# A change to a kernel

A Trainium2 kernel in raw Bass for eight cores. Each change is traced through the code before it is run; then its result is given, and at the end why.

## The inputs

From the reference program:

~~~python
D_MODEL = 2048
BATCH = 1
SEQ = 512
DEPTH = 1
CONV_WIDTH = D_MODEL // 2
CONV_K = 3
MLSTM_WIDTH = D_MODEL - CONV_WIDTH
MLSTM_HEADS = 4
MLSTM_V = MLSTM_WIDTH // MLSTM_HEADS
MLSTM_QK = MLSTM_V // 2
MLSTM_CHUNK = 64
N_GATE_COLS = 2 * 2 * MLSTM_HEADS
IN_SIZES = [CONV_WIDTH, CONV_WIDTH, CONV_WIDTH,
            MLSTM_HEADS * MLSTM_QK, MLSTM_HEADS * MLSTM_QK,
            MLSTM_WIDTH, MLSTM_WIDTH, N_GATE_COLS]
IN_COLS = sum(IN_SIZES)
PEER_HEADS = 8
N_KEYS = 128
N_EXPERTS = N_KEYS * N_KEYS
PEER_TOPK = 16
PEER_KEY_DIM = 256
PEER_BLOCK = 128
LN_EPS = 1e-5
ALPHA = (2 * DEPTH) ** 0.25
BETA = (8 * DEPTH) ** -0.25
kernel_name = 'hybrid_conv_mlstm_peer_deepnorm_adaln'
_drawn_inputs = setup_inputs
def setup_inputs(seed: int = 0) -> dict:
    key = jax.random.key(seed)
    ks = jax.random.split(key, 20)
    D = D_MODEL
    nrm = lambda k, shape, std: jax.random.normal(k, shape, jnp.float32) * std
    f_bias = jnp.linspace(3.0, 6.0, MLSTM_HEADS)
    gate_offset = jnp.tile(jnp.stack([jnp.zeros(MLSTM_HEADS), f_bias])[None], (2, 1, 1)).reshape(N_GATE_COLS)
    b_in = nrm(ks[5], (DEPTH, IN_COLS), 0.02).at[:, -N_GATE_COLS:].add(gate_offset)
    return {
        'x': nrm(ks[0], (BATCH, SEQ, D), 1.0),
        'c': nrm(ks[1], (BATCH, D), 1.0),
        'w_ada': nrm(ks[2], (DEPTH, D, 6 * D), D ** -0.5),
        'b_ada': nrm(ks[3], (DEPTH, 6 * D), 0.02),
        'w_in': nrm(ks[4], (DEPTH, D, IN_COLS), D ** -0.5),
        'b_in': b_in,
        'conv_w': nrm(ks[6], (DEPTH, CONV_K, CONV_WIDTH), CONV_K ** -0.5),
        'conv_b': nrm(ks[7], (DEPTH, CONV_WIDTH), 0.02),
        'mlstm_norm_w': 1.0 + nrm(ks[8], (DEPTH, MLSTM_WIDTH), 0.02),
        'w_out': nrm(ks[9], (DEPTH, D, D), BETA * D ** -0.5),
        'ln1_w': 1.0 + nrm(ks[10], (DEPTH, D), 0.02),
        'ln1_b': nrm(ks[11], (DEPTH, D), 0.02),
        'peer_wq': nrm(ks[12], (DEPTH, D, PEER_HEADS * PEER_KEY_DIM), D ** -0.5),
        'peer_subkeys': nrm(ks[13], (DEPTH, PEER_HEADS, 2, N_KEYS, PEER_KEY_DIM // 2), (PEER_KEY_DIM // 2) ** -0.5),
        'peer_u': nrm(ks[14], (DEPTH, N_EXPERTS, D), D ** -0.5),
        'peer_v': nrm(ks[15], (DEPTH, N_EXPERTS, D), BETA),
        'ln2_w': 1.0 + nrm(ks[16], (DEPTH, D), 0.02),
        'ln2_b': nrm(ks[17], (DEPTH, D), 0.02),
    }
def setup_inputs(seed=0):
    import zlib
    import numpy as np
    out = dict(_drawn_inputs(seed))
    spreads = {}
    factors = {'conv_b': 3.76, 'mlstm_norm_w': 6.079, 'ln2_w': 2.894, 'ln2_b': 2.826}
    for name, (base, spread) in spreads.items():
        noise = np.random.default_rng([zlib.crc32(name.encode()), seed]).standard_normal(out[name].shape)
        drawn = base * np.exp(spread * noise) if base else spread * noise
        out[name] = __import__('jax').numpy.asarray(drawn.astype(out[name].dtype))
    for name, factor in factors.items():
        out[name] = (out[name] * factor).astype(out[name].dtype)
    return out
~~~

## The kernel

This version passes the check below. Parts that the changes do not touch are left out, as marked.

~~~python
from contextlib import ExitStack
import numpy as np
import concourse.bass as bass
from concourse import mybir
ALU = mybir.AluOpType
ACT = mybir.ActivationFunctionType
F32 = mybir.dt.float32
U32 = mybir.dt.uint32
AX_X = mybir.AxisListType.X
NCORES = 8
P = 128
T, D = 512, 2048
OWN = T // NCORES
F = D // 2
HALO, UOWN = OWN + 2, OWN + 32
NT, KD = T // P, D // P
CH = 512
NC = D // CH
HEADS, DK, DV = 4, 128, 256
HT = HEADS * OWN
PH, TOPK, NK = 8, 16, 128
NE = NK * NK
LN_EPS = 1e-5
ALPHA = 2.0 ** 0.25
LOWEST = float(np.finfo(np.float32).min)
KB = 1024
SH1, SC1, G1, SH2, SC2, G2 = range(6)
GB_COL, GC_COL, HIN_COL, Q_COL, K_COL, V_COL, O_COL, GATE_COL = 0, 1024, 2048, 3072, 3584, 4096, 5120, 6144
QUERY_PAIRS = {"wqA": (0, 2), "wqB": (1, 3)}
PARTS = 4
PART_K = KD // PARTS
def chunk_loads(*chunks):
    return [(c, q) for c in chunks for q in range(PARTS)]
def pair_loads(*chunks):
    return [(c, q) for q in range(PARTS) for c in chunks]
ADA = ("sc1", "sh1", "g1", "sc2", "sh2", "g2")
ADA_V = {"sc1": SC1, "sh1": SH1, "g1": G1, "sc2": SC2, "sh2": SH2, "g2": G2}
def ada_loads(v, first=0, last=KD):
    return [(v, k) for k in range(first, last)]
def quad_loads(*chunks):
    return [(c, q) for q in range(PARTS) for c in chunks]
EARLY = 4
BUSY = 8
G2_FIRST = 8
def g1_pieces(i):
    return EARLY + i * (KD - EARLY) // (KD // 2), EARLY + (i + 1) * (KD - EARLY) // (KD // 2)
def key_loads():
    return [load for i in range(KD // 2) for load in ([("kt", i // 2)] if i % 2 == 0 else []) + ada_loads("g1", *g1_pieces(i))]
LOADS = (ada_loads("sc1") + ada_loads("sh1") + ada_loads("g1", 0, EARLY) + chunk_loads("q0") + key_loads() + ada_loads("sc2") + pair_loads("o0", "o1")
         + ada_loads("sh2") + pair_loads("v0", "v1") + quad_loads("hin0", "hin1", "gc0", "gc1") + pair_loads("gb0", "gb1")
         + pair_loads("out0", "out2") + pair_loads("out1", "out3") + pair_loads("wq0", "wq2") + pair_loads("wq1", "wq3")
         + ada_loads("g2", 0, G2_FIRST))
LOAD = {name: n for n, name in enumerate(LOADS)}
SLOTS = 14
JOINS = {0: list(range(8)), LOAD[("hin0", 0)]: [8, 9, 10, 11], LOAD[("gb0", 0)]: [12, 13]}
HOT_SLOTS = (12, 13)
def ring():
    order, slot = [], []
    for n in range(len(LOADS)):
        order = JOINS.get(n, []) + order
        slot.append(order[0])
        order = order[1:] + order[:1]
    return slot
SLOT = ring()
USE = [SLOT[:n].count(SLOT[n]) for n in range(len(LOADS))]
LAST_USE = [max(n for n in range(len(LOADS)) if SLOT[n] == s) for s in range(SLOTS)]
ENDS = {"o0": "o", "o1": "o", "hin0": "hl", "hin1": "hl", "gc0": "hl", "gc1": "hl", "v0": "hv1", "v1": "hv1", "gb0": "gb", "gb1": "gb", "out0": "outA", "out2": "outA",
        "out1": "outB", "out3": "outB", "wq0": "wqA", "wq2": "wqA", "wq1": "wqB", "wq3": "wqB"}
IN_CHUNKS = {"q0": Q_COL, "o0": O_COL, "o1": O_COL + CH, "v0": V_COL, "v1": V_COL + CH, "hin0": HIN_COL,
             "hin1": HIN_COL + CH, "gc0": GC_COL, "gc1": GC_COL + CH, "gb0": GB_COL, "gb1": GB_COL + CH}
BIASED = ["q0", "o0", "o1", "hin0", "hin1", "gc0", "gc1", "gb0", "gb1"]
JOBS = ([f"xt{k}" for k in range(KD)] + [f"halo{i}" for i in range(3)] + ["sc1", "sh1", "q0", "gates", "qt", "gsum"]
        + [f"g{i}" for i in range(KD // 2)] + ["cols", "s0", "sel", "own_m", "own_e", "s1", "den", "o"]
        + [f"pu{i}" for i in range(KD // 2)] + ["hv0", "hv1", "g1r0", "g1r1", "hin", "gc", "hl", "sc2r0", "sc2r1",
                                                "sh2r0", "sh2r1", "ln1w0", "ln1w1", "ln1b0", "ln1b1", "gb", "ct", "ht",
                                                "gbt", "yt", "outA", "outB", "fold_z1", "fold_x1", "ut0", "ut1",
                                                "wqA", "qtA", "keyA", "ln2w0", "ln2w1", "ln2b0", "ln2b1",
                                                "wqB", "qtB", "keyB"])
BANK = {name: n % 7 for n, name in enumerate(JOBS)}
GROUP, LOOK = 8, 4
BANK |= {"ids": 0, "m": 5, "base": 6, "slots": 6, "wt": 2, "g2r0": 0, "g2r1": 1, "y0": 5, "y1": 6, "fold_z2": 0}
BANK |= {f"ht{i}": 1 + i % 4 for i in range(OWN // LOOK)}
BANK |= {f"look{i}": i % 5 for i in range(OWN // LOOK)}
BANK |= {f"w{i}": (3 + i) % 5 for i in range(OWN // GROUP)}
ADA_BANK = 7
JOBS += (["ids"] + [f"ht{i}" for i in range(OWN // LOOK)] + ["m", "base"] + [f"look{i}" for i in range(OWN // LOOK)]
         + ["slots", "wt"] + [f"w{i}" for i in range(OWN // GROUP)] + ["g2r0", "g2r1", "y0", "y1", "fold_z2"])
JOB = {name: n for n, name in enumerate(JOBS)}
assert len(JOB) == len(JOBS)
BANK_USES = {name: sum(BANK[other] == BANK[name] for other in JOBS[:JOB[name]]) for name in JOBS}
PICKS = PH // 2 * TOPK
CHUNKS = PICKS
BATCH = 16
G2_AMONG, G2_LATE = 52, 12
GATHERS = []
for pick in range(PICKS):
    if pick >= G2_AMONG and pick % 2 == 0 and G2_FIRST + (pick - G2_AMONG) // 2 < G2_LATE:
        GATHERS.append(("g2", G2_FIRST + (pick - G2_AMONG) // 2))
    GATHERS.append(("u", pick))
GATHERS += [("g2", k) for k in range(G2_LATE, KD)]
CHUNK_ORDER = [sum((n >> b & 1) << 5 - b for b in range(6)) for n in range(CHUNKS)]
GATHERS += [("v", c) for c in CHUNK_ORDER]
GATHER = {name: n for n, name in enumerate(GATHERS)}
G_SLOTS = 12
AT_RANK, AT_LOOK, AT_PLACE, AT_HOT, AT_INDEX = 31, 33, 41, 43, 52
LOOK_ORDER = list(range(12, 16)) + list(range(12))
ROW_CHUNK = 8
ROUND = float(2 ** 23)
class Order:
    def __init__(self, eng, sem):
        self.eng, self.sem, self.n = eng, sem, 0
    def mark(self, ins):
        ins.then_inc(self.sem, 1)
        self.n += 1
    def settle(self):
        self.eng.wait_ge(self.sem, self.n)
    def link(self, ins):
        self.mark(ins)
        self.settle()
def build_layer():
    nc = bass.Bass("TRN2", target_bir_lowering=False)
    def dram(name, shape, dt=F32):
        return nc.dram_tensor(name, shape, dt, kind="ExternalInput").ap()
    x_nat = dram("x_nat", [P, NT, D])
    x_halo_d = dram("x_halo", [HALO, D])
    valid_d = dram("valid", [P, 1])
    first_d = dram("first", [P, 1])
    c_d = dram("c", [P, KD])
    ada_d = dram("w_ada", [6, KD, P, D])
    b_ada_d = dram("b_ada", [NC, 6, CH])
    in_d = dram("w_in", [len(IN_CHUNKS), PARTS, P, PART_K, CH])
    kt_d = dram("w_kt", [PARTS, P, HEADS, CH])
    wg_d = dram("w_gate", [P, KD, 32])
    b_own_d = dram("b_own", [len(BIASED), CH])
    b_v_d = dram("b_v", [1, HEADS * DV])
    b_k_d = dram("b_k", [DK, HEADS])
    b_gate_d = dram("b_gate", [16, 1])
    conv_w_d = dram("conv_w", [P, 3, 8])
    conv_b_d = dram("conv_b", [P, 8])
    norm_d = dram("norm_w", [HEADS * DV])
    out_w_d = dram("w_out", [NC, PARTS, P, PART_K, CH])
    wq_d = dram("w_q", [NC, PARTS, P, PART_K, CH])
    sk_d = dram("subkeys", [P, 2 * PH, NK])
    ln_d = dram("ln", [NC, 4, CH])
    pu_d = dram("peer_u", [NE, D])
    pv_d = dram("peer_v", [NE, D])
    out_d = nc.dram_tensor("out", [OWN, D], F32, kind="ExternalOutput").ap()
    with ExitStack() as ctx:
        def at(name, shape, offset, dt=F32):
            return nc.alloc_sbuf_tensor_at(name, shape, dt, offset=offset)
        def sem(name):
            return ctx.enter_context(nc.semaphore(name))
        base = (nc.sbuf_base + 31) // 32 * 32
        XN, UT, GT, PR, V = base + 64 * KB, base + 96 * KB, base + 128 * KB, base + 144 * KB, base + 152 * KB
        slot_at = [base + 8 * KB * i for i in range(8)] + [XN + 8 * KB * i for i in range(4)] + [UT, UT + 8 * KB]
        slots = [at(f"slot{s}", [P, PART_K, CH], slot_at[s]) for s in range(SLOTS)]
        slots_ada = [at(f"slot_ada{s}", [P, D], slot_at[s]) for s in range(SLOTS)]
        xn = at("xn", [P, NT, D], XN)
        u_t = at("u_t", [P, KD, T], UT)
        pu_t = at("pu_t", [P, KD, HT], UT)
        og, conv = at("og", [P, CH], UT + 16 * KB), at("conv", [P, 8, OWN], UT + 18 * KB)
        hin, ch, hl = (at(n, [P, CH], UT + (20 + 2 * i) * KB) for i, n in enumerate(("hin", "ch", "hl")))
        hl_t = at("hl_t", [P, 4, 2, 2], UT + 26 * KB)
        gb, tap = at("gb", [P, CH], UT + 28 * KB), at("tap", [P, 8, OWN], UT + 30 * KB)
        u2_t, q_tok2 = at("u2_t", [P, KD, OWN], UT + 16 * KB), at("q_tok2", [P, 2, CH], UT + 20 * KB)
        q_t2, scores = at("q_t2", [P, 2, 4, P], UT + 24 * KB), at("scores", [P, 4, 2, NK], UT + 28 * KB)
        g_t = at("g_t", [P, KD, HT], GT)
        y_t = at("y_t", [P, KD, OWN], GT)
        hm = at("hm", [P, 2, DV], GT + 8 * KB)
        ch_t = at("ch_t", [P, 8, HALO], GT + 12 * KB)
        pick_at = [GT]
        def scratch(name, shape, dt=F32):
            t = at(name, shape, pick_at[0], dt)
            n = 4
            for m in shape[1:]:
                n *= m
            pick_at[0] += (n + 31) // 32 * 32
            return t
        ws2 = scratch("ws2", [P, 2, NK])
        top_s, top_i, top_f = scratch("top_s", [P, 2, TOPK]), scratch("top_i", [P, 2, TOPK], U32), scratch("top_f", [P, 2, TOPK])
# ... lines 181 to 192 left out
        chosen, junk = at("chosen", [P, NK], GT), at("junk", [P, LOOK, NK], hot_at)
        assert pick_at[0] <= GT + 8 * KB, pick_at[0] - GT
        hot = [at(f"hot{i}", [P, BATCH, NK], a) for i, a in enumerate((PR, GT + 8 * KB, slot_at[HOT_SLOTS[0]], slot_at[HOT_SLOTS[1]]))]
        hot_t = [hot[2], hot[3]] + [at(f"hot_t{i}", [P, BATCH, NK], UT + (16 + 8 * i) * KB) for i in range(2)]
        hot_e = [at(f"hot_e{i}", [P, GROUP, NK], UT + (16 + 4 * i) * KB) for i in range(4)]
# ... lines 198 to 201 left out
        def small(name, shape, dt=F32):
            t = at(name, shape, dedupe_at[0], dt)
            n = 4
            for m in shape[1:]:
                n *= m
            dedupe_at[0] += (n + 31) // 32 * 32
            return t
        split = small("split", [P, 3, P])
        minus_id = small("minus_id", [P, 2, OWN])
        rank, e_t = small("rank", [P, NK]), small("e_t", [P, OWN])
        rank_t, minus_p, c_t, w_t = (small(n, [P, OWN]) for n in ("rank_t", "minus_p", "c_t", "w_t"))
        base_rank = small("base_rank", [P, 1])
        assert dedupe_at[0] <= V + 40 * KB
        bits = at("bits", [P, 2, OWN], cand_at, U32)
        index_f, index = at("index_f", [P, 3, CHUNKS], cand_at), at("index", [P, CHUNKS], hot_at, U32)
        p_w = at("p_w", [P, NT, 2, HT], PR)
        own_rows16 = at("own_rows16", [16, 16, OWN], PR)
        wg, gate_part = at("wg", [P, KD, 32], PR), at("gate_part", [P, T], PR + 2 * KB)
        norm_row = at("norm_row", [P, 2 * DV], PR)
        b_v = at("b_v_row", [1, HEADS * DV], PR + 4 * KB)
        sk_t = at("sk_t", [P, 2 * PH, NK], PR)
        mods = at("mods", [P, 7, CH], V)
# ... lines 224 to 226 left out
        q_tok = at("q_tok", [P, CH // 2], GT + 14 * KB)
        gate_t = at("gate_t", [HEADS, 4, T], V + 16 * KB)
        g_m, g_b = at("g_m", [HEADS, 2, T], V + 24 * KB), at("g_b", [HEADS, 2, T], V + 28 * KB)
        m_own, em_own = at("m_own", [P, 2, HT], V + 24 * KB), at("em_own", [P, 2, HT], V + 26 * KB)
        r_den, n_den = at("r_den", [P, 2, HT], V + 28 * KB), at("n_den", [P, 2, HT], V + 30 * KB)
# ... lines 232 to 239 left out
        def const(name, shape, dt=F32):
            t = at(name, shape, const_at[0], dt)
            n = 4
            for m in shape[1:]:
                n *= m
            const_at[0] += (n + 31) // 32 * 32
            return t
        ident, ones = const("ident", [P, P]), const("ones", [P, P])
        fold, fold_diff, pair = const("fold", [P, P]), const("fold_diff", [P, P]), const("pair", [P, OWN])
        mask = const("mask_sb", [P, NT, 2, OWN])
        iota, earlier = const("iota", [P, NK]), const("earlier", [P, P])
        b_own = const("b_own_sb", [len(BIASED), CH])
        u_own = const("u_own", [P, KD, UOWN])
        q_t = const("q_t", [P, HEADS, OWN])
        cols = const("cols", [P, NT, 3, 2, HEADS])
        cond, c_raw = const("cond", [P, KD]), const("c_raw", [P, KD])
        sc1_c, sh1_c = const("sc1_c", [P, KD]), const("sh1_c", [P, KD])
        conv_w, conv_b = const("conv_w_sb", [P, 3, 8]), const("conv_b_sb", [P, 8])
        first = const("first_sb", [P, 1])
        valid, b_k, b_gate = const("valid_sb", [P, 1]), const("b_k_sb", [P, HEADS]), const("b_gate_sb", [P, 1])
        stat, mv, rstd = const("stat", [P, 5, 4, 6]), const("mv", [P, 5, 2]), const("rstd", [P, 5])
        shift, folded = const("shift", [P, 5]), const("folded", [P, 3])
        assert const_at[0] <= nc.sbuf_usable_end, (const_at[0], nc.sbuf_usable_end)
        gather_after = sorted(LAST_USE[n] for n in range(SLOTS) if n not in HOT_SLOTS)
        gather_at = [slot_at[SLOT[n]] for n in gather_after]
        assert len(gather_at) == G_SLOTS
        gathered = [at(f"gathered{i}", [P, D], gather_at[i]) for i in range(G_SLOTS)]
        ps = ctx.enter_context(nc.psum_tensor("ps", [P, 8, CH], F32))
        def bank(name):
            return ps[:, BANK[name], :]
        x_in = [sem(f"x_in{n}") for n in range(NT)]
        halo_in, x_own_kept = sem("halo_in"), sem("x_own_kept")
        small_in, b_gate_in = sem("small_in"), sem("b_gate_in")
        c_in = sem("c_in")
        slot_in = [sem(f"slot_in{s}") for s in range(SLOTS)]
        slot_free = [sem(f"slot_free{s}") for s in range(SLOTS)]
        ada_done = sem("ada_done")
        mods_in = sem("mods_in")
        norm_in, bv_in, sk_in = (sem(n) for n in ("norm_in", "bv_in", "sk_in"))
        ln_kept = sem("ln_kept")
        const_made = sem("const_made")
        pool_order, dve_order, act_order = sem("pool_order"), sem("dve_order"), sem("act_order")
        job_done = sem("job_done")
        bank_free = [sem(f"bank_free{b}") for b in range(8)]
        c_sigd, cond_made = sem("c_sigd"), sem("cond_made")
        sqrt_asked, sqrt_made = sem("sqrt_asked"), sem("sqrt_made")
        norm_asked, xn_made, halo_made, xt_kept, halo_kept = (sem(n) for n in (
            "norm_asked", "xn_made", "halo_made", "xt_kept", "halo_kept"))
        row_made = sem("row_made")
        row_kept = {v: sem(f"row_kept_{v}") for v in ADA[2:]}
        mod_cols, ut_made, uo_made = sem("mod_cols"), sem("ut_made"), sem("uo_made")
        mods_clear, gate_part_kept, hot_made = sem("mods_clear"), sem("gate_part_kept"), sem("hot_made")
# ... lines 292 to 301 left out
            "u2_made", "u2_doubled", "ut2_kept", "q2_kept", "qt2_kept"))
        fold_asked = sem("fold_asked")
        sc_kept = sem("sc_kept")
        gexp_asked, gexp_made, picked = (sem(n) for n in ("gexp_asked", "gexp_made", "picked"))
        gathered_in = [sem(f"gathered_in{i}") for i in range(G_SLOTS)]
        summed, late_added = sem("summed"), sem("late_added")
        dotted = sem("dotted")
        split_made, hot1_made, hot2_made, m_added = (sem(n) for n in ("split_made", "hot1_made", "hot2_made", "m_added"))
        hot_t_kept, counted, rank_made, looked, slot_made = (sem(n) for n in (
            "hot_t_kept", "counted", "rank_made", "looked", "slot_made"))
        hot_p_made, hot_e_made, hot_e_used, index_made = (sem(n) for n in (
            "hot_p_made", "hot_e_made", "hot_e_used", "index_made"))
        acted, wgt_split, hot_w_made, w_kept = (sem(n) for n in ("acted", "wgt_split", "hot_w_made", "w_kept"))
        out_made, out_sent = sem("out_made"), sem("out_sent")
        block = ctx.enter_context(nc.Block())
        def load_src(name):
            chunk, q = name
            if chunk in ADA:
                return ada_d[ADA_V[chunk], q]
            if chunk == "kt":
                return kt_d[q]
            if chunk in IN_CHUNKS:
                return in_d[list(IN_CHUNKS).index(chunk), q]
            return (out_w_d if chunk.startswith("out") else wq_d)[int(chunk[-1]), q]
        def await_used(eng, n):
            chunk, q = LOADS[n]
            if chunk in ADA and q == KD - 1:
                eng.wait_ge(ada_done, ADA.index(chunk) + 1)
            elif chunk == "kt":
                eng.wait_ge(job_done, JOB[f"g{2 * q + 1}"] + 1)
            elif chunk not in ADA and q == PARTS - 1:
                eng.wait_ge(job_done, JOB[ENDS.get(chunk, chunk)] + 1)
            else:
                eng.wait_ge(slot_free[SLOT[n]], sum(1 for m in range(n + 1) if SLOT[m] == SLOT[n] and frees(m)))
        def frees(n):
            chunk, q = LOADS[n]
            return chunk != "kt" and q < (KD if chunk in ADA else PARTS) - 1
        @block.sync
        def _(sp):
            for n in range(NT):
                sp.dma_start(xn[:, n, :], x_nat[:, n, :]).then_inc(x_in[n], 16)
            sp.dma_start(x_halo[:, :], x_halo_d).then_inc(halo_in, 16)
            for n, name in enumerate(LOADS):
                s = SLOT[n]
                before = [m for m in range(n) if SLOT[m] == s]
                if before:
                    await_used(sp, before[-1])
                elif s >= 8:
                    sp.wait_ge(job_done, JOB["pu7" if s < 12 else "hv1"] + 1)
                dst = slots[s][:, :, :]
                sp.dma_start(dst.rearrange("p k c -> p (k c)") if name[0] in ADA else dst, load_src(name)
                             ).then_inc(slot_in[s], 16)
            for i in range(2):
                sp.wait_ge(out_made, i + 1)
                sp.dma_start(out_d[:, i * CH:(i + 1) * CH], z2[0:OWN, i * CH:(i + 1) * CH]).then_inc(out_sent, 16)
            sp.wait_ge(out_sent, 64)
        @block.gpsimd
        def _(pool):
            order = Order(pool, pool_order)
            order.mark(pool.memset(ident[:, :], 0.0))
            order.mark(pool.memset(ones[:, :], 1.0))
            order.mark(pool.memset(mods[:, :, :], 0.0))
            order.mark(pool.memset(u_own[:, :, HALO:UOWN], 0.0))
            order.mark(pool.memset(cond_pad[:, :, :], 0.0))
            order.mark(pool.memset(gate_sum[:, :], 0.0))
            order.mark(pool.memset(b_gate[:, :], 0.0))
            order.mark(pool.memset(fold[:, :], 0.0))
            order.mark(pool.memset(earlier[:, :], 0.0))
            order.settle()
            pool.sem_inc(mods_clear, 1)
            for c in range(NC):
                order.link(pool.affine_select(out=gate_sum[:, :].rearrange("p (g m) -> p g m", m=32)[:, :, 0:HEADS],
                                              in_=gate_sum[:, :].rearrange("p (g m) -> p g m", m=32)[:, :, 0:HEADS],
                                              compare_op=ALU.not_equal, fill=1.0, base=-32 * c,
                                              pattern=[[-HEADS, 4], [-1, HEADS]], channel_multiplier=1))
            order.mark(pool.affine_select(out=ident[:, :], in_=ident[:, :], compare_op=ALU.not_equal, fill=1.0,
                                          base=0, pattern=[[-1, P]], channel_multiplier=1))
# ... lines 379 to 394 left out
            for g in range(4):
                pool.dma_start(b_gate[32 * g:32 * g + HEADS, :], b_gate_d[HEADS * g:HEADS * (g + 1), :]
                               ).then_inc(b_gate_in, 16)
            waited = 0
            last_expert = pool.to_reg(NE - 1)
            for n, (table, j) in enumerate(GATHERS):
                s = n % G_SLOTS
                if n < G_SLOTS:
                    await_used(pool, gather_after[n])
                elif GATHERS[n - G_SLOTS][0] == "u":
                    pool.wait_ge(dotted, GATHERS[n - G_SLOTS][1] + 1)
                elif GATHERS[n - G_SLOTS][0] == "g2":
                    k = GATHERS[n - G_SLOTS][1]
                    pool.wait_ge(ada_done, len(ADA)) if k == KD - 1 else pool.wait_ge(late_added, k - G2_FIRST + 1)
                else:
                    pool.wait_ge(summed, CHUNK_ORDER.index(GATHERS[n - G_SLOTS][1]) + 1)
                if table == "u" and j // TOPK + 1 > waited:
                    waited = j // TOPK + 1
                    pool.wait_ge(picked, waited)
                if table == "u":
                    pool.indirect_dma_start(gathered[s][:, :], None, pu_d[:, :],
                                            bass.IndirectOffsetOnAxis(ap=expert[:, j:j + 1], axis=0)
                                            ).then_inc(gathered_in[s], 16)
                elif table == "g2":
                    pool.dma_start(gathered[s][:, :], ada_d[G2, j]).then_inc(gathered_in[s], 16)
                else:
                    if j == CHUNK_ORDER[0]:
                        pool.wait_ge(index_made, 1)
                    pool.indirect_dma_start(gathered[s][:, :], None, pv_d[:, :],
                                            bass.IndirectOffsetOnAxis(ap=index[:, j:j + 1], axis=0),
                                            bounds_check=last_expert, oob_is_err=False).then_inc(gathered_in[s], 16)
        @block.scalar
        def _(act):
            order = Order(act, act_order)
            act.dma_start(c_raw[:, :], c_d).then_inc(c_in, 16)
            for dst, src in ((wg[:, :, :], wg_d), (first[:, :], first_d), (b_own[:, :], b_own_d), (b_k[:, :], b_k_d),
                             (conv_w[:, :, :], conv_w_d), (conv_b[:, :], conv_b_d), (valid[:, :], valid_d)):
                act.dma_start(dst, src).then_inc(small_in, 16)
            act.wait_ge(mods_clear, 1)
            for c in range(NC):
                act.dma_start(mods[32 * c:32 * c + 1, 0:6, :], b_ada_d[c:c + 1]).then_inc(mods_in, 16)
                act.dma_start(mods[32 * c:32 * c + 4, 6, :], ln_d[c]).then_inc(mods_in, 16)
            def ready(name):
                act.wait_ge(job_done, JOB[name] + 1)
            def copied(name, sem_kept, dst, src, func=ACT.Copy, **more):
                ready(name)
                order.link(act.activation(dst, src, func, **more))
                act.sem_inc(bank_free[BANK[name]], 1)
                act.sem_inc(sem_kept, 1)
            def root(n, width, rows=P):
                act.wait_ge(sqrt_asked, n)
                act.activation(rstd[0:rows, 0:width], rstd[0:rows, 0:width], ACT.Sqrt).then_inc(sqrt_made, 1)
# ... lines 447 to 474 left out
            for i in range(KD // 2):
# ... lines 476 to 481 left out
                if i == 5:
                    act.wait_ge(gate_step, 2)
                    act.activation(g_b[:, :, :], g_b[:, :, :], ACT.Exp, scale=-1.0).then_inc(gate_act, 1)
            for name, dst in (("own_m", m_own), ("own_e", em_own)):
                copied(name, own_kept, dst[:, :, :], bank(name).rearrange("p (d n) -> p d n", d=2))
            act.wait_ge(d_made, 1)
            act.activation(p_w[:, :, :, :], p_w[:, :, :, :], ACT.Exp, scale=-1.0).then_inc(e_made, 1)
# ... lines 489 to 503 left out
            def kept_row(name, sem_kept, row, func=ACT.Copy, **more):
                for j in range(2):
                    copied(f"{name}{j}", sem_kept, row[:, j * CH:(j + 1) * CH], bank(f"{name}{j}"), func, **more)
# ... lines 507 to 535 left out
            for i, a in enumerate("AB"):
# ... lines 537 to 543 left out
                for h in (2 * i, 2 * i + 1):
                    act.wait_ge(gexp_asked, h + 1)
                    act.activation(gate[:, h, :], best_s[:, :], ACT.Exp, bias=neg_max[:, h:h + 1],
                                   accum_out=g_sum[:, h:h + 1]).then_inc(gexp_made, 1)
            def one_hot(dst, minus, first, n, sem_made):
                for t in range(n):
                    order.mark(act.activation(dst[:, t, :], iota[:, :], ACT.Abs, bias=minus[:, first + t:first + t + 1]))
                order.settle()
                order.link(act.activation(dst[:, :, :], dst[:, :, :], ACT.Relu, scale=-1.0, bias=1.0))
                act.sem_inc(sem_made, 1)
# ... lines 554 to 591 left out
        def _(dve):
            order = Order(dve, dve_order)
            def ready(name):
                dve.wait_ge(job_done, JOB[name] + 1)
            def root(n, width, rows=P):
                order.settle()
                dve.tensor_scalar(rstd[0:rows, 0:width], mv[0:rows, 0:width, 1], LN_EPS, None, ALU.add
                                  ).then_inc(sqrt_asked, 1)
                dve.wait_ge(sqrt_made, n)
                order.link(dve.reciprocal(rstd[0:rows, 0:width], rstd[0:rows, 0:width]))
            def ada_row(v):
                dve.wait_ge(mods_in, 16 * 2 * NC)
                dve.wait_ge(ada_done, ADA.index(v) + 1)
                row = mods[:, ADA.index(v), :]
                dve.tensor_tensor(row, ps[:, ADA_BANK, :], row, ALU.add).then_inc(row_made, 1)
            def folded_root(n, asked):
                order.settle()
                dve.sem_inc(fold_asked, 1)
                ready(asked)
                order.link(dve.tensor_copy(folded[:, :], bank(asked)[:, 0:3]))
                dve.sem_inc(bank_free[BANK[asked]], 1)
                order.link(dve.scalar_tensor_tensor(mv[:, 0, 1:2], folded[:, 2:3], folded[:, 2:3], folded[:, 1:2],
                                                    ALU.mult, ALU.add))
                root(n, 1)
            def row_stats(z, n, rows=P):
                for q in range(NC):
                    order.mark(dve.bn_stats(stat[0:rows, n, q, :], z[:, q * CH:(q + 1) * CH]))
                order.settle()
                order.mark(dve.bn_aggr(mv[0:rows, n, :], stat[0:rows, n, :, :]))
# ... lines 621 to 634 left out
            def column(name):
                return bank(name)[:, 0:KD].rearrange("p (b c) -> p c b", c=NC)
# ... lines 637 to 657 left out
            dve.tensor_tensor(q_bk[:, :].rearrange("p (h t) -> p h t", t=OWN), q_t[:, :, :],
                              b_k[:, :].unsqueeze(2).to_broadcast([P, HEADS, OWN]), ALU.mult).then_inc(qbk_made, 1)
            ready("gsum")
            for g in range(4):
# ... lines 662 to 843 left out
            def take_dot(j):
                n = GATHER[("u", j)]
                s = n % G_SLOTS
                dve.wait_ge(gathered_in[s], 16 * (n // G_SLOTS + 1))
                dve.scalar_tensor_tensor(gathered[s][:, :], gathered[s][:, :], 1.0, u2_twice[:, :], ALU.mult, ALU.mult,
                                         accum_out=dots[:, j:j + 1]).then_inc(dotted, 1)
            def rank_experts():
                ready("m")
                order.link(dve.tensor_scalar(chosen[:, :], bank("m")[:, 0:NK], 1.0, None, ALU.min))
                dve.sem_inc(bank_free[BANK["m"]], 1)
                order.link(dve.tensor_tensor_scan(rank[:, :], chosen[:, :], chosen[:, :], 0.0, ALU.add, ALU.max))
                dve.sem_inc(counted, 1)
                ready("base")
                order.link(dve.tensor_copy(base_rank[:, :], bank("base")[:, 0:1]))
                dve.sem_inc(bank_free[BANK["base"]], 1)
                order.link(dve.tensor_scalar(rank[:, :], rank[:, :], base_rank[:, 0:1], -1.0, ALU.add, ALU.add))
                dve.sem_inc(rank_made, 1)
            def look_up(n):
                g = LOOK_ORDER[n]
                ready(f"look{n}")
                if g < 12:
                    dve.wait_ge(hot1_made, OWN // BATCH + g * LOOK // BATCH + 1) if g < 8 else dve.wait_ge(
                        hot2_made, OWN // GROUP + (g - 8) * LOOK // GROUP + 1)
                for i in range(LOOK):
# ... lines 868 to 874 left out
            def place():
                r, c = (bits[:, i, :] for i in range(2))
                order.mark(dve.scalar_tensor_tensor(e_t[:, :], minus_id[:, 0, :], float(NK), minus_id[:, 1, :], ALU.mult, ALU.add))
                order.link(dve.tensor_copy(r, rank_t[:, :]))
                order.mark(dve.tensor_scalar(c, r, 7, None, ALU.logical_shift_right))
                order.mark(dve.tensor_scalar(r, r, P - 1, None, ALU.bitwise_and))
                order.settle()
                order.mark(dve.tensor_copy(c_t[:, :], c))
                order.mark(dve.tensor_copy(minus_p[:, :], r))
                order.settle()
                order.link(dve.tensor_scalar(minus_p[:, :], minus_p[:, :], -1.0, None, ALU.mult))
                dve.sem_inc(slot_made, 1)
            def one_of_chunks(g):
                return (iota[:, 0:CHUNKS].unsqueeze(1).to_broadcast([P, GROUP, CHUNKS]),
                        c_t[:, g * GROUP:(g + 1) * GROUP].unsqueeze(2).to_broadcast([P, GROUP, CHUNKS]))
            def hot_experts(g):
                if g >= 4:
                    dve.wait_ge(hot_e_used, g - 3)
                e = hot_e[g % 4]
                order.link(dve.tensor_tensor(e[:, :, CHUNKS:], *one_of_chunks(g), ALU.is_equal))
                order.link(dve.tensor_tensor(e[:, :, 0:CHUNKS], e[:, :, CHUNKS:],
                                             e_t[:, g * GROUP:(g + 1) * GROUP].unsqueeze(2).to_broadcast([P, GROUP, CHUNKS]),
                                             ALU.mult))
                dve.sem_inc(hot_e_made, 1)
            def compare_chunks(g):
                order.link(dve.tensor_tensor(hot_w[g % 2][:, :, :], *one_of_chunks(g), ALU.is_equal))
# ... lines 901 to 903 left out
                order.mark(dve.tensor_scalar(n, bank("slots")[:, CHUNKS:2 * CHUNKS], 1.0, None, ALU.max))
                order.mark(dve.tensor_scalar(none, bank("slots")[:, CHUNKS:2 * CHUNKS], 0.0, float(NE), ALU.is_equal, ALU.mult))
                order.settle()
                order.link(dve.reciprocal(n, n))
                order.link(dve.scalar_tensor_tensor(e, bank("slots")[:, 0:CHUNKS], -1.0, n, ALU.mult, ALU.mult))
                dve.sem_inc(bank_free[BANK["slots"]], 1)
# ... lines 910 to 929 left out
            for j in range(PICKS):
# ... lines 931 to 940 left out
                if j == AT_INDEX:
                    list_experts()
                if j >= PICKS - 3 and j < PICKS - 1:
                    compare_chunks(j - (PICKS - 3))
            dve.wait_ge(acted, 1)
# ... lines 946 to 977 left out
            for j in range(2):
                own = slice(j * CH, (j + 1) * CH)
                order.link(dve.scalar_tensor_tensor(z2[:, own], z2[:, own], folded[:, 0:1], ln2w_row[:, own],
                                                    ALU.subtract, ALU.mult))
                dve.scalar_tensor_tensor(z2[:, own], z2[:, own], rstd[:, 0:1], ln2b_row[:, own],
                                         ALU.mult, ALU.add).then_inc(out_made, 1)
        @block.tensor
        def _(pe):
            def claim(name):
                if BANK_USES[name]:
                    pe.wait_ge(bank_free[BANK[name]], BANK_USES[name])
                return bank(name)
            def finish(ins):
                ins.then_inc(job_done, 1)
            def loaded(name):
                pe.wait_ge(slot_in[SLOT[LOAD[name]]], 16 * (USE[LOAD[name]] + 1))
                return slots[SLOT[LOAD[name]]]
            def used(ins, name):
                ins.then_inc(slot_free[SLOT[LOAD[name]]], 1)
            def bias_pick(chunk, rows=OWN):
                n = BIASED.index(chunk)
                return ident[0:len(BIASED), n:n + 1].to_broadcast([len(BIASED), rows])
            def add_ada(v, first=0, last=KD):
                n = ADA.index(v)
                if first == 0 and n:
                    pe.wait_ge(row_made, n)
                for k in range(first, last):
                    w = loaded((v, k))
                    for c in range(NC):
                        mm = pe.matmul(ps[32 * c:32 * c + 32, ADA_BANK, :], cond_pad[:, k, :], w[:, c, :],
                                       start=k == 0, stop=k == KD - 1)
                    if k < KD - 1:
                        used(mm, (v, k))
                    else:
                        mm.then_inc(ada_done, 1)
            def add_late_ada(k):
                n = GATHER[("g2", k)]
                s = n % G_SLOTS
                pe.wait_ge(gathered_in[s], 16 * (n // G_SLOTS + 1))
                for c in range(NC):
                    mm = pe.matmul(ps[32 * c:32 * c + 32, ADA_BANK, :], cond_pad[:, k, :], gathered[s][:, c * CH:(c + 1) * CH],
                                   start=False, stop=k == KD - 1)
                mm.then_inc(ada_done if k == KD - 1 else late_added, 1)
            def ada_columns(v):
                pe.wait_ge(row_made, ADA.index(v) + 1)
                out = claim(v)
                for b in range(PARTS):
                    mm = pe.matmul(out[:, b * NC:(b + 1) * NC], mods[:, ADA.index(v), b * P:(b + 1) * P], ident[:, 0:P:32],
                                   start=True, stop=True)
                finish(mm)
            def spread_row(name, tile, picks):
                for j in range(2):
                    out = claim(f"{name}{j}")
                    for i in range(2):
                        mm = pe.matmul(out[i * OWN:(i + 1) * OWN, :], picks(2 * i + j), mods[:, tile, :], start=True, stop=True)
                    finish(mm)
            def spread_mod(name, v):
                pe.wait_ge(row_made, ADA.index(v) + 1)
                spread_row(name, ADA.index(v), lambda c: ident[:, 32 * c:32 * c + 1].to_broadcast([P, OWN]))
            def spread_ln(name, q):
                spread_row(name, 6, lambda c: ident[:, 32 * c + q:32 * c + q + 1].to_broadcast([P, OWN]))
            def project_quad():
# ... lines 1040 to 1045 left out
                for c in range(4):
                    pe.matmul(beside[32 * c:32 * c + 32, :], bias_pick(chunks[c], 32), b_own[:, :],
                              start=True, stop=False)
                for q in range(PARTS):
                    w = [loaded((c, q)) for c in chunks]
                    for i in range(PART_K):
                        k = q * PART_K + i
                        for c in range(4):
                            mm = pe.matmul(outs[c], own_rows(k), w[c][:, i, :], start=False, stop=k == KD - 1)
                            if k == KD - 1 and c % 2:
                                finish(mm)
                        mm = [pe.matmul(beside[32 * c:32 * c + 32, :], u_own[:, k, OWN:UOWN], w[c][:, i, :],
                                        start=False, stop=k == KD - 1) for c in range(4)]
                    if q < PARTS - 1:
                        for c in range(4):
                            used(mm[c], (chunks[c], q))
                finish(mm[3])
            def project_pair(name, chunks, rows, bias=False, parts=(0, PARTS)):
                out = bank(name) if parts[0] else claim(name)
                outs = out[0:OWN, :], out[OWN:P, :]
                if bias and not parts[0]:
                    for i in range(2):
                        pe.matmul(outs[i], bias_pick(chunks[i]), b_own[:, :], start=True, stop=False)
                for q in range(*parts):
                    w = [loaded((c, q)) for c in chunks]
                    for i in range(PART_K):
                        k = q * PART_K + i
                        mm = [pe.matmul(outs[s], rows(k), w[s][:, i, :], start=not bias and k == 0, stop=k == KD - 1)
# ... lines 1074 to 1079 left out
            def transposed(name, src):
                out = claim(name)
                for b in range(4):
                    mm = pe.transpose(out[:, b * P:(b + 1) * P], src[:, b * P:(b + 1) * P], ident[:, :])
                finish(mm)
            def fold_stats(name, n):
                pe.wait_ge(fold_asked, n)
                out = claim(name)
                pe.matmul(out[:, 0:2], fold[:, :], mv[:, 0, :], start=True, stop=True)
                finish(pe.matmul(out[:, 2:3], fold_diff[:, :], mv[:, 0, 0:1], start=True, stop=True))
            def own_rows(k):
                return u_own[:, k, 0:OWN]
# ... lines 1092 to 1152 left out
            def score(n):
                out = bank(f"s{n // 2}") if n % 2 else claim(f"s{n // 2}")
                c = out[:, n % 2 * HT:(n % 2 + 1) * HT]
                pe.matmul(c, ones[:, :], q_bk[:, :], start=True, stop=False)
                for k in range(KD):
                    mm = pe.matmul(c, u_t[:, k, n * P:(n + 1) * P], g_t[:, k, :], start=False, stop=k == KD - 1)
                if n % 2:
                    finish(mm)
# ... lines 1161 to 1295 left out
            for n, g in enumerate(LOOK_ORDER):
# ... lines 1297 to 1300 left out
                finish(mm)
            out = claim("slots")[:, 0:2 * CHUNKS]
            for g in range(OWN // GROUP):
                pe.wait_ge(hot_p_made, g * GROUP // BATCH + 1)
# ... lines 1305 to 1310 left out
            finish(mm)
            for k in range(G2_FIRST, G2_LATE):
                add_late_ada(k)
            unread = claim("y1")
# ... lines 1315 to 1332 left out
            outs = [claim(f"y{c}")[i * OWN:(i + 1) * OWN, :] for i in range(2) for c in range(2)]
            for j, chunk in enumerate(CHUNK_ORDER):
                n = GATHER[("v", chunk)]
                s = n % G_SLOTS
                pe.wait_ge(gathered_in[s], 16 * (n // G_SLOTS + 1))
                for c in (0, 2, 1, 3):
                    mm = pe.matmul(outs[c], w_slot[:, chunk, :], gathered[s][:, c * CH:(c + 1) * CH],
                                   start=j == 0, stop=j == CHUNKS - 1)
                    if j == CHUNKS - 1 and c >= 2:
                        finish(mm)
                if j < CHUNKS - 1:
# ... lines 1344 to 1346 left out
            fold_stats("fold_z2", 3)
    return nc
def chunked(w, columns):
    return np.stack([w[:, c:c + CH].reshape(PARTS, PART_K, P, CH).transpose(0, 2, 1, 3) for c in columns])
def folded_order(w):
    return w.reshape(2, -1, P, w.shape[1]).transpose(1, 0, 2, 3).reshape(w.shape)
def kernel(x, c, w_ada, b_ada, w_in, b_in, conv_w, conv_b, mlstm_norm_w, w_out, ln1_w, ln1_b, peer_wq, peer_subkeys,
           peer_u, peer_v, ln2_w, ln2_b):
    from concourse.bass_utils import run_bass_kernel_spmd
    x, w_in, b_in, w_out = (np.asarray(a)[0] for a in (x, w_in, b_in, w_out))
    shared = {
        "x_nat": x.reshape(NT, P, D).transpose(1, 0, 2),
        "c": np.asarray(c)[0].reshape(KD, P).T,
        "w_ada": np.asarray(w_ada)[0].reshape(KD, P, 6, D).transpose(2, 0, 1, 3),
        "b_ada": np.asarray(b_ada)[0].reshape(6, NC, CH)[[ADA_V[v] for v in ADA]].transpose(1, 0, 2),
        "w_in": chunked(w_in, IN_CHUNKS.values()),
        "w_kt": w_in[:, K_COL:K_COL + CH].reshape(PARTS, CH, HEADS, DK).transpose(0, 3, 2, 1),
        "w_gate": np.pad(w_in[:, GATE_COL:].reshape(KD, P, 16).transpose(1, 0, 2), ((0, 0), (0, 0), (0, 16))),
        "b_own": np.stack([b_in[IN_CHUNKS[n]:IN_CHUNKS[n] + CH] for n in BIASED]),
        "b_v": b_in[None, V_COL:V_COL + HEADS * DV],
        "b_k": b_in[K_COL:K_COL + CH].reshape(HEADS, DK).T,
        "b_gate": b_in[GATE_COL:, None],
        "conv_w": np.asarray(conv_w)[0].reshape(3, 8, P).transpose(2, 0, 1),
        "conv_b": np.asarray(conv_b)[0].reshape(8, P).T,
        "norm_w": np.asarray(mlstm_norm_w)[0],
        "w_out": chunked(np.concatenate([folded_order(w_out[F:]), folded_order(w_out[:F])]), range(0, D, CH)),
        "w_q": chunked(folded_order(np.asarray(peer_wq)[0]), range(0, D, CH)),
        "subkeys": np.asarray(peer_subkeys)[0].reshape(2 * PH, NK, P).transpose(2, 0, 1),
        "ln": np.stack([np.asarray(a)[0] for a in (ln1_w, ln1_b, ln2_w, ln2_b)]).reshape(4, NC, CH).transpose(1, 0, 2),
        "peer_u": np.asarray(peer_u)[0], "peer_v": np.asarray(peer_v)[0],
    }
    shared = {name: np.ascontiguousarray(a) for name, a in shared.items()}
    maps = []
    for core in range(NCORES):
        own = np.arange(core * OWN, (core + 1) * OWN)
        near = np.concatenate([own, [own[0] - 1, own[-1] + 1]])
        beside = np.zeros((4, 32, 1), np.float32)
        beside[:, :2, 0] = (near[OWN:] >= 0) & (near[OWN:] < T)
        maps.append(dict(
            shared, x_halo=np.ascontiguousarray(x[np.clip(near, 0, T - 1)]),
            valid=beside.reshape(P, 1), first=np.full((P, 1), own[0], np.float32)))
    r = run_bass_kernel_spmd(build_layer(), maps, core_ids=list(range(NCORES)))
    return np.concatenate([r.results[core]["out"] for core in range(NCORES)])[None]
~~~

## The check

Each version is built for the chip and then run in the instruction-level simulator with its race detector on. The run must end, and the outputs must be finite and agree with the reference within bounds. A version can fail by a data race, a semaphore race, a deadlock, NaN or inf, wrong values, a read of memory that it has not written, or a refusal by the build. The simulator fills memory that was never written with NaN and refuses most reads of bytes that still belong to an earlier tile.

## Change 1, to the kernel above

~~~diff
--- before.py
+++ after.py
@@ -87,6 +87,7 @@
          + ["slots", "wt"] + [f"w{i}" for i in range(OWN // GROUP)] + ["g2r0", "g2r1", "y0", "y1", "fold_z2"])
 JOB = {name: n for n, name in enumerate(JOBS)}
 assert len(JOB) == len(JOBS)
+assert all(n % 2 == SLOT[n] % 2 and SLOT[n - n % 2] // 2 == SLOT[n] // 2 for n in range(len(LOADS)))
 BANK_USES = {name: sum(BANK[other] == BANK[name] for other in JOBS[:JOB[name]]) for name in JOBS}
 PICKS = PH // 2 * TOPK
 CHUNKS = PICKS
@@ -126,10 +127,9 @@
     valid_d = dram("valid", [P, 1])
     first_d = dram("first", [P, 1])
     c_d = dram("c", [P, KD])
-    ada_d = dram("w_ada", [6, KD, P, D])
+    weights_d = dram("weights", [len(LOADS) // 2, P, 2 * D])
+    late_d = dram("w_ada_late", [KD - G2_FIRST, P, D])
     b_ada_d = dram("b_ada", [NC, 6, CH])
-    in_d = dram("w_in", [len(IN_CHUNKS), PARTS, P, PART_K, CH])
-    kt_d = dram("w_kt", [PARTS, P, HEADS, CH])
     wg_d = dram("w_gate", [P, KD, 32])
     b_own_d = dram("b_own", [len(BIASED), CH])
     b_v_d = dram("b_v", [1, HEADS * DV])
@@ -138,8 +138,6 @@
     conv_w_d = dram("conv_w", [P, 3, 8])
     conv_b_d = dram("conv_b", [P, 8])
     norm_d = dram("norm_w", [HEADS * DV])
-    out_w_d = dram("w_out", [NC, PARTS, P, PART_K, CH])
-    wq_d = dram("w_q", [NC, PARTS, P, PART_K, CH])
     sk_d = dram("subkeys", [P, 2 * PH, NK])
     ln_d = dram("ln", [NC, 4, CH])
     pu_d = dram("peer_u", [NE, D])
@@ -154,6 +152,7 @@
         XN, UT, GT, PR, V = base + 64 * KB, base + 96 * KB, base + 128 * KB, base + 144 * KB, base + 152 * KB
         slot_at = [base + 8 * KB * i for i in range(8)] + [XN + 8 * KB * i for i in range(4)] + [UT, UT + 8 * KB]
         slots = [at(f"slot{s}", [P, PART_K, CH], slot_at[s]) for s in range(SLOTS)]
+        slot_pairs = [at(f"slot_pair{i}", [P, 2 * D], slot_at[2 * i]) for i in range(SLOTS // 2)]
         slots_ada = [at(f"slot_ada{s}", [P, D], slot_at[s]) for s in range(SLOTS)]
         xn = at("xn", [P, NT, D], XN)
         u_t = at("u_t", [P, KD, T], UT)
@@ -271,7 +270,7 @@
         halo_in, x_own_kept = sem("halo_in"), sem("x_own_kept")
         small_in, b_gate_in = sem("small_in"), sem("b_gate_in")
         c_in = sem("c_in")
-        slot_in = [sem(f"slot_in{s}") for s in range(SLOTS)]
+        pair_in = [sem(f"pair_in{i}") for i in range(SLOTS // 2)]
         slot_free = [sem(f"slot_free{s}") for s in range(SLOTS)]
         ada_done = sem("ada_done")
         mods_in = sem("mods_in")
@@ -314,15 +313,6 @@
         acted, wgt_split, hot_w_made, w_kept = (sem(n) for n in ("acted", "wgt_split", "hot_w_made", "w_kept"))
         out_made, out_sent = sem("out_made"), sem("out_sent")
         block = ctx.enter_context(nc.Block())
-        def load_src(name):
-            chunk, q = name
-            if chunk in ADA:
-                return ada_d[ADA_V[chunk], q]
-            if chunk == "kt":
-                return kt_d[q]
-            if chunk in IN_CHUNKS:
-                return in_d[list(IN_CHUNKS).index(chunk), q]
-            return (out_w_d if chunk.startswith("out") else wq_d)[int(chunk[-1]), q]
         def await_used(eng, n):
             chunk, q = LOADS[n]
             if chunk in ADA and q == KD - 1:
@@ -341,16 +331,15 @@
             for n in range(NT):
                 sp.dma_start(xn[:, n, :], x_nat[:, n, :]).then_inc(x_in[n], 16)
             sp.dma_start(x_halo[:, :], x_halo_d).then_inc(halo_in, 16)
-            for n, name in enumerate(LOADS):
+            for n in range(0, len(LOADS), 2):
                 s = SLOT[n]
-                before = [m for m in range(n) if SLOT[m] == s]
-                if before:
-                    await_used(sp, before[-1])
-                elif s >= 8:
+                for slot in (s, s + 1):
+                    last = [m for m in range(n) if SLOT[m] == slot]
+                    if last:
+                        await_used(sp, last[-1])
+                if s >= 8 and not last:
                     sp.wait_ge(job_done, JOB["pu7" if s < 12 else "hv1"] + 1)
-                dst = slots[s][:, :, :]
-                sp.dma_start(dst.rearrange("p k c -> p (k c)") if name[0] in ADA else dst, load_src(name)
-                             ).then_inc(slot_in[s], 16)
+                sp.dma_start(slot_pairs[s // 2][:, :], weights_d[n // 2]).then_inc(pair_in[s // 2], 16)
             for i in range(2):
                 sp.wait_ge(out_made, i + 1)
                 sp.dma_start(out_d[:, i * CH:(i + 1) * CH], z2[0:OWN, i * CH:(i + 1) * CH]).then_inc(out_sent, 16)
@@ -416,7 +405,7 @@
                                             bass.IndirectOffsetOnAxis(ap=expert[:, j:j + 1], axis=0)
                                             ).then_inc(gathered_in[s], 16)
                 elif table == "g2":
-                    pool.dma_start(gathered[s][:, :], ada_d[G2, j]).then_inc(gathered_in[s], 16)
+                    pool.dma_start(gathered[s][:, :], late_d[j - G2_FIRST]).then_inc(gathered_in[s], 16)
                 else:
                     if j == CHUNK_ORDER[0]:
                         pool.wait_ge(index_made, 1)
@@ -990,7 +979,7 @@
             def finish(ins):
                 ins.then_inc(job_done, 1)
             def loaded(name):
-                pe.wait_ge(slot_in[SLOT[LOAD[name]]], 16 * (USE[LOAD[name]] + 1))
+                pe.wait_ge(pair_in[SLOT[LOAD[name]] // 2], 16 * (USE[LOAD[name]] + 1))
                 return slots[SLOT[LOAD[name]]]
             def used(ins, name):
                 ins.then_inc(slot_free[SLOT[LOAD[name]]], 1)
@@ -1375,6 +1364,17 @@
         "ln": np.stack([np.asarray(a)[0] for a in (ln1_w, ln1_b, ln2_w, ln2_b)]).reshape(4, NC, CH).transpose(1, 0, 2),
         "peer_u": np.asarray(peer_u)[0], "peer_v": np.asarray(peer_v)[0],
     }
+    w_ada, w_in, w_kt, w_out, w_q = (shared.pop(name) for name in ("w_ada", "w_in", "w_kt", "w_out", "w_q"))
+    shared["w_ada_late"] = w_ada[G2, G2_FIRST:]
+    def load(chunk, q):
+        if chunk in ADA:
+            return w_ada[ADA_V[chunk], q]
+        if chunk == "kt":
+            return w_kt[q].reshape(P, D)
+        if chunk in IN_CHUNKS:
+            return w_in[list(IN_CHUNKS).index(chunk), q].reshape(P, D)
+        return (w_out if chunk.startswith("out") else w_q)[int(chunk[-1]), q].reshape(P, D)
+    shared["weights"] = np.stack([load(*name) for name in LOADS]).reshape(len(LOADS) // 2, 2, P, D).transpose(0, 2, 1, 3).reshape(len(LOADS) // 2, P, 2 * D)
     shared = {name: np.ascontiguousarray(a) for name, a in shared.items()}
     maps = []
     for core in range(NCORES):
~~~

### Trace

1. The diff, hunk by hunk.
- A module-level assertion over `SLOT`.
- `ada_d`, `in_d`, `kt_d` go; `weights_d` [len(LOADS)//2, 128, 4096] and `late_d` [8, 128, 2048] come.
- `out_w_d`, `wq_d` go.
- `slot_pairs`, seven SBUF names [128, 4096] at `slot_at[2 * i]`.
- `slot_in` (14 semaphores) becomes `pair_in` (7).
- `load_src` goes.
- The SP loop steps by 2, awaits both slots of a pair, issues one DMA.
- The Pool `g2` DMA reads `late_d[j - G2_FIRST]`.
- `loaded` waits on `pair_in[... // 2]`.
- The host packs the arrays.

2. Counts in `LOADS`: sc1 at 0-15, sh1 16-31, g1 pieces 0-3 at 32-35, q0 36-39, key_loads 40-55, sc2 56-71, o 72-79, sh2 80-95, v 96-103, quad 104-119, gb 120-127, out0/out2 128-135, out1/out3 136-143, wqA 144-151, wqB 152-159, g2 160-167. Total 168, so 84 pairs and no odd load left over.

3. Does the ring keep pairs together? For n = 0..103 the slot is n % 8. At 104 the order is [0..7] and [8..11] is put in front: 104→8, 105→9, 106→10, 107→11, 108..115→0..7, 116..119→8..11. At 120 the order is [0..7, 8..11] and [12, 13] goes in front: 120→12, 121→13, 122..129→0..7, 130..133→8..11, 134→12, 135→13. Later cycles have length 14, up to 162→12, 163→13, 164..167→0..3. Even n always has an even slot and n+1 the next one. The assertion holds, and `USE[n] == USE[n + 1]` within each pair.

4. Are the two slots of a pair adjacent bytes? `slots` are 4 × 512 × 4 = 8192 bytes per partition. Slots 0-7 lie 8 KB apart from base; 8-11 at XN, XN+8K, XN+16K, XN+24K; 12 and 13 at UT and UT+8K. `slot_pairs[6]` covers UT to UT+16K. Each pair tensor is 4096 × 4 = 16384 bytes and covers precisely its two slots. No SBUF is added, since these are further names over the same bytes. The PE reads the bytes as `slots[...]` after they were written as `slot_pair`; the address and layout match, and the DMA writes every byte of both halves.

5. Is the DMA legal? Source and destination are both [128, 4096] fp32, rows of 16 KB. The Trainium skill states that the slowest dimension decides the engine count, and 128 gives 16. It also limits HWDGE descriptors to 65,535 per engine; eight 16 KB contiguous rows each are far below. The increment is 16.

6. Are all old waits kept for both slots? For n=8, s=0: `last` is [0], then [1], so SP waits for the release of sc1 0 and sc1 1. For n=0, both lists are empty and s < 8: no wait, as formerly. For n=104, s=8: both lists empty, the leftover `last` (that of slot 9) is empty, so `pu7` is awaited before XN is overwritten. For n=106 the same. For n=120, s=12: `hv1`, which guarded pu_t. For n=134 the predecessors are 120 and 121, both awaited. For n=166, s=2: predecessors 152 and 153. `await_used` receives the load's own index, so its `slot_free` count over `range(n + 1)` stays valid.

7. Can the semaphore be met too early, or by a different increment? `pair_in[0]` gains 16 at load 0/1, 16 more at 8/9. The PE waits 16 × (USE+1): 16 for sc1 0 and sc1 1, 32 for sc1 8 and sc1 9. The second DMA on the semaphore is issued only after both halves were released, and each release follows a PE wait on `pair_in`. So two DMAs of one pair are never in flight together. The warning that early engine completions of a later DMA fill an earlier count therefore does not bite here.

8. Does the stricter wait make a cycle? Even load n now also waits for the release of its neighbour's predecessor, n-7 in the eight-slot ring. A cycle needs the PE to want load n before it is finished with n-7. For ada loads the neighbours are pieces k, k+1 with k even; `EARLY`=4 and `G2_FIRST`=8 keep the splits even. Pair and quad chunks sit together: `project_quad` shows the loads of one q being taken together; for `project_pair` the line `w = [loaded((c, q)) for c in chunks]` does the same. Its release lines are left out, but they are unchanged.

9. What of the mixed region? Here kt0 is 40 with g1 4 at 41; g1 5, 6 at 42-43; kt1 44 with g1 7; 8, 9 at 46-47; kt2 48 with 10; 11, 12 at 50-51; kt3 52 with 13; 14, 15 at 54-55. Pair 48/49 waits for job `g1` (kt0) and for g1 piece 4, whose load belongs to step 0. kt2 is wanted at step 4. Pair 52/53 waits for job `g3` and piece 7 of step 2; kt3 is wanted at step 6. Pair 40/41 waits for pieces 0 and 1. The loop body of the PE that takes these is left out; under the order in which `key_loads` lists them there is slack of two steps or more.

10. Ends of chunks: pair 22/23 waits for sc1 14 and `ada_done` 1, while sh1 needs the sc1 row first anyway (`row_made`). Pair 38/39 waits for sh1 15; q0's projection needs the modulated rows. Pair 46/47 waits for q0 parts 2 and 3, job `q0` standing before `g0` in `JOBS`. Pairs 78/79, 86/87, 102/103 and 114/115 have predecessors from the end of one ada row or from both members of one pair. Loads 130-133 wait on job `hl` throughout. No demand runs backwards.

11. Do the gathers still wait properly? `gather_after` and `await_used(pool, ...)` are unaltered: they await consumption by the PE, which itself follows the pair's arrival. Could a gather into one half begin while the pair DMA still writes? No: the release of that half requires the PE to have passed the full count for the pair DMA.

12. Host packing. `load` gives [128, 2048] for each kind: ada directly; kt from [DK, HEADS, CH]; `o0` hits `IN_CHUNKS` before the `out` test; `wq2` takes index 2 of w_q. Stack [168, P, D] → (84, 2, P, D) → transpose (84, P, 2, D) → (84, P, 4096): columns 0-2047 are load 2i, 2048-4095 are load 2i+1. This matches slots s and s+1. kt rows of HEADS × CH fill the slot contiguously as formerly.

13. Late rows: `w_ada[G2, 8:]` is [8, P, D]; Pool asks for j = 8..15, giving indices 0..7. All five old names are popped, and both new ones are supplied, made contiguous afterwards.

14. Weighing. No fault was found. The riskiest new access is the single DMA over two slots, of which one half might still be read; `for slot in (s, s + 1):` with `await_used(sp, last[-1])` closes it, and USE equal within pairs closes the semaphore arithmetic. The remaining doubt is the left-out PE order around kt and the ada pieces. The forecast is that the version will pass.

Verdict before the run: it passes the check (chance of passing: 91 in 100).

### Result

The version read memory that it had not written, or went out of bounds.

~~~text
RuntimeError: Attempt to read data for sbuf tensor slot0_43 (id: 6) accessed memory that's potentially conflicting with
  - slot_pair0_57 (line 148, 
~~~

## Trying a fix

The message concerns a read through `slot0` (`slot0_43`, id 6); `slot_pair0_57` and line 148, the allocation inside `at`, belong to the conflicting tensor, and the rest is cut. The change's SP loop writes loads 0 and 1 as `slot_pairs[0]`. The PE waits for 16 on `pair_in[0]`, but `loaded` still returns `slots[0]`. The address and bytes match, as step 4 says, yet the simulator refuses this read, because the data was written under another tensor's name. Formerly writer and reader both used `slots[s]`. The repair must make them share one tensor: `loaded` has to return half of the pair, shaped [128, 4, 512] as its callers expect. Changing `loaded` covers every pair and all its callers, and keeps the single DMA. The other changed DMA already writes and reads `gathered`.

~~~diff
--- before.py
+++ after.py
@@ -153,5 +153,5 @@
         slot_at = [base + 8 * KB * i for i in range(8)] + [XN + 8 * KB * i for i in range(4)] + [UT, UT + 8 * KB]
         slots = [at(f"slot{s}", [P, PART_K, CH], slot_at[s]) for s in range(SLOTS)]
-        slot_pairs = [at(f"slot_pair{i}", [P, 2 * D], slot_at[2 * i]) for i in range(SLOTS // 2)]
+        slot_pairs = [at(f"slot_pair{i}", [P, 2 * PART_K, CH], slot_at[2 * i]) for i in range(SLOTS // 2)]
         slots_ada = [at(f"slot_ada{s}", [P, D], slot_at[s]) for s in range(SLOTS)]
         xn = at("xn", [P, NT, D], XN)
@@ -340,5 +340,6 @@
                 if s >= 8 and not last:
                     sp.wait_ge(job_done, JOB["pu7" if s < 12 else "hv1"] + 1)
-                sp.dma_start(slot_pairs[s // 2][:, :], weights_d[n // 2]).then_inc(pair_in[s // 2], 16)
+                sp.dma_start(slot_pairs[s // 2][:, :, :].rearrange("p k c -> p (k c)"), weights_d[n // 2]
+                             ).then_inc(pair_in[s // 2], 16)
             for i in range(2):
                 sp.wait_ge(out_made, i + 1)
@@ -981,5 +982,6 @@
             def loaded(name):
                 pe.wait_ge(pair_in[SLOT[LOAD[name]] // 2], 16 * (USE[LOAD[name]] + 1))
-                return slots[SLOT[LOAD[name]]]
+                s = SLOT[LOAD[name]]
+                return slot_pairs[s // 2][:, s % 2 * PART_K:(s % 2 + 1) * PART_K, :]
             def used(ins, name):
                 ins.then_inc(slot_free[SLOT[LOAD[name]]], 1)
~~~

Writer and reader now name the same pair tensor. Its shape is [128, 8, 512], so each half starts 8192 bytes apart and the space is unchanged. `loaded` returns a view instead of a tensor, and its printed callers only index it. A left-out use of `slots`, or a deadlock in the mixed key and `g1` region that the early stop hid, could still fail. The recounted waits there show slack, so passing is likely. Chance of passing: 85 in 100.

The patched version passed the check.

The run confirms that reading through a view of `slot_pairs` satisfies the check and that no deadlock or race was hidden behind the refusal; the patched version was not run on a chip. Bytes, waits and the single DMA stay as they were, so the patch only quiets the check on naming. Nothing of the change is given up. No printed line now uses `slots` or `slots_ada`; those allocations could go.

## Why change 1 failed

The rule, from the message and the stated check, is that most reads of bytes last written under one allocation are refused when made under another, even at the same address.

In the kernel before the change, `dst = slots[s][:, :, :]`, merely rearranged for the ada loads, kept write and read on one tensor.

By the code a chip would read the intended bytes: the Trainium skill's SBUF page describes an operand as a start address with steps and counts, with no name (not run).

The trace in hindsight. Step 4 met the access and passed over it: "The PE reads the bytes as `slots[...]` after they were written as `slot_pair`; the address and layout match". It assumed that equal addresses satisfy the check, although the check refuses "most reads of bytes that still belong to an earlier tile". The old SP loop was a hint, since it rearranged `slots[s]` for ada loads although `slots_ada` existed.

Step 14 therefore ranked the wrong access as riskiest; the certain failure was the very first weight read.

Step 8's statement that ada neighbours are pieces k, k+1 with k even is false for `g1` from piece 4 on: pieces 5 and 6, and 11 and 12, form pairs, while 4, 7, 10 and 13 sit beside a `kt` load. Step 9 lists these correctly. The patched version's pass bears out the finding of steps 8 to 10 that the stricter waits make no cycle.

To carry over. When a change writes through a new `alloc_sbuf_tensor_at` name over existing bytes, check that every reader of the bytes so written uses that tensor or a view of it; matching address and layout do not satisfy this simulator.
